# Hybrid block step with gated heads, pooling, spatial gating and feed-forward

A Trainium2 kernel in Tile, and a series of changes to it. Each change is traced through the code, then its result is given.

The kernel normalises ten 128-token rows in `z` with `scale_row`, transposes them on PE into "sd" PSUM banks, and modulates each column block into float32r high and low parts, `uT[k][g]`, for three token groups. `dense` forms a projection in an "mm" bank from three matmuls per `k` (high by high, high by low, low by high), and ScalarE evicts the k, v and q results into "s" slots of SBUF. The gates, the four heads, the pooling and spatial branches and the feed-forward part follow, with DRAM scratch between phases. In the first part the engine handles are wrapped in `Pinned`, so those instructions keep their program order, while later work may be reordered once its operands and slots are ready. Semaphores come from the tracked accesses of each tile, and a slot or bank is given back after the last access to its tile.

## The kernel

This version passes the check below. Parts that the changes do not touch are left out, as marked.

~~~python
from contextlib import ExitStack
import concourse.bass as bass
import concourse.tile as tile
from concourse import mybir
from concourse._compat import with_exitstack
F32 = mybir.dt.float32
F32R = mybir.dt.float32r
AF = mybir.ActivationFunctionType
ALU = mybir.AluOpType
PSUM = bass.MemoryType.PSUM
DRAM = bass.MemoryType.DRAM
P = 128
D = 1024
KT = D // P
NSAMP = 1024
T = 1280
NT = T // P
GROUPS = ((0, 512), (512, 512), (1024, 256))
H = 4
EPS = 1e-6
POOL_WINDOWS = (2, 4, 8, 16)
GRID_W = 64
GRID_H = NSAMP // GRID_W
PCW = NSAMP + 256
NFF = 32
NTMP, NRAW, NHL = 5, 2, 3
POOL_LO = (2, 5)
I_XP, I_SU, I_Q, I_K, I_V, I_O, I_BR = 0, 4, 8, 12, 16, 20, 24
C_COND, C_BA, C_G1, C_G2, C_PS, C_GS, C_GM, NCOLS = 0, 16, 32, 40, 48, 52, 56, 60
class Pinned:
    def __init__(self, tc, eng):
        self.tc, self.eng = tc, eng
    def __getattr__(self, op):
        def run(*args, **kw):
            return self.tc.keep_in_program_order(getattr(self.eng, op)(*args, **kw))
        return run
@with_exitstack
def hybrid_step(
    ctx: ExitStack,
    tc: tile.TileContext,
    xs, cols, consts, sel8, w_ada, b_ada, w_in, w_sv, w_gate, bg, m0, w_branch, w_out,
    w_ff1, w_ff2, w_pool, w_sgu, b_sgu, pcnt, state, gfin,
    y_out, st_out, m_out,
):
    nc = tc.nc
    engines = nc.vector, nc.scalar, nc.gpsimd, nc.tensor
    V, A, G, PE = engines
    SP = nc.sync
    cp = ctx.enter_context(tc.tile_pool(name="cp", bufs=1))
    dp = ctx.enter_context(tc.tile_pool(name="dp", bufs=1, space=DRAM))
    pa, pw = ExitStack(), ExitStack()
    sp = pa.enter_context(tc.tile_pool(name="sp", bufs=59))
    wp = pw.enter_context(tc.tile_pool(name="wp", bufs=NRAW))
    tp = pw.enter_context(tc.tile_pool(name="tp", bufs=NTMP))
    pp = pa.enter_context(tc.tile_pool(name="pp", bufs=3, space=PSUM))
    def slot(name, dt=F32R):
        return sp.tile([P, 512], dt, tag="s", name=name)
    def tmp(name, dt=F32):
        return tp.tile([P, 512], dt, tag="t", name=name)
    def ps_mm(name):
        return pp.tile([P, 512], F32, tag="mm", name=name, bufs=3)
    def ps_sd(name):
        return pp.tile([P, 512], F32, tag="sd", name=name, bufs=5)
    def small(shape, name, bufs=4):
        return cp.tile(shape, F32, tag=f"sm{shape[-1]}", name=name, bufs=bufs)
    def fetch_w(src, name):
        raw = wp.tile([P, 1024], F32, tag="raw", name=f"raw_{name}")
        SP.dma_start(raw, src)
        return raw
    def load_w(src, name, raw=None, eng=V):
        raw = fetch_w(src, name) if raw is None else raw
        hi = wp.tile([P, 1024], F32R, tag="hi", name=f"hi_{name}", bufs=NHL)
        lo = wp.tile([P, 1024], F32R, tag="lo", name=f"lo_{name}", bufs=NHL)
        A.copy(hi, raw)
        eng.tensor_tensor(lo, raw, hi.bitcast(F32), ALU.subtract)
        return hi, lo
    def split_pair(name):
        parts = []
        for g in (0, 1):
            hi, lo = slot(f"{name}h{g}"), slot(f"{name}l{g}")
            parts.append((hi, lo))
        c = slot(f"{name}c")
        parts.append((c[:, 0:256], c[:, 256:512]))
        return parts
    def split_part(name, g):
        if g < 2:
            return slot(f"{name}h{g}"), slot(f"{name}l{g}")
        c = slot(f"{name}c")
        return c[:, 0:256], c[:, 256:512]
    def put_split(part, val):
        hi, lo = part
        V.tensor_copy(hi, val)
        V.tensor_tensor(lo, val, hi.bitcast(F32), ALU.subtract)
    def dense(ps, w, acts, g, ks=range(KT)):
        n = GROUPS[g][1]
        whi, wlo = w
        for k in ks:
            ahi, alo = acts[k][g]
            s = slice(k * P, (k + 1) * P)
            PE.matmul(ps[:, :n], whi[:, s], ahi, start=k == 0, stop=False)
            PE.matmul(ps[:, :n], whi[:, s], alo, start=False, stop=False)
            PE.matmul(ps[:, :n], wlo[:, s], ahi, start=False, stop=k == KT - 1)
    def rstd_of(ssq, n, name):
        r = small([P, 16], f"rs_{name}")
        V.tensor_scalar(r[:, :n], ssq, 1.0 / n_of[name[0]], EPS, ALU.mult, ALU.add)
        G.tensor_tensor(r[:, :n], r[:, :n], neghalf[:, :n], ALU.pow)
        return r
    n_of = {"x": D, "f": D, "v": 512, "h": P}
    ccol = cp.tile([P, NCOLS], F32, name="ccol")
    shl = cp.tile([P, KT, 4], F32R, name="shl")
    z = cp.tile([P, 10 * D], F32, name="z")
    cp.tile([P, 24], F32, name="pad1")
    cst = cp.tile([P, 3 * P + 2], F32, name="cst")
# ... lines 114 to 117 left out
    neghalf = cp.tile([P, 16], F32, name="neghalf")
    V.memset(neghalf, -0.5)
    a1 = cp.tile([P, KT, 2], F32, name="a1")
    sh1 = cp.tile([P, KT, 2], F32, name="sh1")
    scr_ya = dp.tile([2, H, P, T], F32, name="scr_ya")
    scr_yb = dp.tile([2, H, P, T], F32, name="scr_yb")
    scr_yc = dp.tile([2, H, P, T], F32, name="scr_yc")
    scr_u = [[dp.tile([P, 512], F32, name=f"scr_u{g}{k}") for k in range(KT)] for g in range(2)]
    scr_mod = dp.tile([2, 4 * D], F32, name="scr_mod")
    xt = [z[:, i * D : (i + 1) * D] for i in range(NT)]
    for i in range(4):
        SP.dma_start(xt[i], xs[i])
    def norm_rows(x, n, name):
        sq = small([P, 2], f"sq_{name}")
        for hf in (0, 1):
            junk = tmp(f"junk_{name}{hf}")
            A.activation(junk, x[:, hf * 512 : hf * 512 + 512], AF.Square, accum_out=sq[:, hf : hf + 1])
        s1 = small([P, 1], f"s1_{name}")
        V.tensor_tensor(s1, sq[:, 0:1], sq[:, 1:2], ALU.add)
        return rstd_of(s1, 1, name)
    def transpose_cols(src, g, k, name):
        ps = ps_sd(f"pt_{name}{g}_{k}")
        for i in range(GROUPS[g][1] // P):
            PE.transpose(ps[:, i * P : (i + 1) * P], src[i][:, k * P : (k + 1) * P], ident)
        return ps
    def modulate_cols(dst, ps, g, k, a, sh, name):
        n, j = GROUPS[g][1], 1 if g == 2 else 0
        val = tmp(f"val_{name}{g}_{k}")
        A.activation(val[:, :n], ps[:, :n], AF.Identity, bias=sh[:, k, j : j + 1], scale=a[:, k, j : j + 1])
        if g < 2:
            A.dma_start(scr_u[g][k], val)
        part = split_part(f"{name}{k}", g)
        put_split(part, val[:, :n])
        dst[k].append(part)
    def scale_row(i):
        r = norm_rows(xt[i], 1, f"x{i}")
        V.tensor_scalar(xt[i], xt[i], r[:, 0:1], None, ALU.mult)
    ada = {}
    for b in (0, 2, 1, 3):
        if b == 1:
            raw_k0 = fetch_w(w_in[I_K], "k0")
        for k in range(KT):
            ada[b, k] = slot(f"wa{b}_{k}", F32)
            SP.dma_start(ada[b, k], w_ada[k * P : (k + 1) * P, b * 512 : (b + 1) * 512])
    raw_v0 = fetch_w(w_in[I_V], "v0")
    for i in range(4, 8):
        SP.dma_start(xt[i], xs[i])
    wg = [slot(f"wg{i}", F32)[:, 0:400].rearrange("p (k c) -> p k c", c=100) for i in range(2)]
    for i in range(2):
        SP.dma_start(wg[i], w_gate[:, 4 * i : 4 * i + 4, :])
    for i in (8, 9):
        SP.dma_start(xt[i], xs[i])
    scond = cp.tile([P, KT, 2], F32, name="scond")
    cview = ccol[:, C_COND : C_COND + 16].rearrange("p (k j) -> p k j", j=2)
    A.activation(scond, cview, AF.Sigmoid)
    V.tensor_tensor(scond, scond, cview, ALU.mult)
    sh0 = cp.tile([P, KT, 4], F32R, name="sh0")
    V.memset(sh0.bitcast(F32), 0.0)
    V.tensor_copy(shl[:, :, 0:2], scond)
    V.tensor_tensor(shl[:, :, 2:4], scond, shl[:, :, 0:2].bitcast(F32), ALU.subtract)
    V.tensor_copy(sh0[:, :, 0:2], scond)
    bav = ccol[:, C_BA : C_BA + 16].unsqueeze(2).to_broadcast([P, 16, 2])
    g1v = ccol[:, C_G1 : C_G1 + 8].unsqueeze(2).to_broadcast([P, 8, 2])
    uT = [[] for _ in range(KT)]
    mrows = [wp.tile([P, 1024], F32, tag=t, name=f"mrow_{t}", bufs=NHL) for t in ("hi", "lo")]
    pms, los = {}, []
    def mod_split(b, ks=range(KT), behind=2):
        if b not in pms:
            pms[b] = ps_sd(f"pm{b}")
        pm = pms[b]
        for k in ks:
            wh, wl = slot(f"wah{b}_{k}"), slot(f"wal{b}_{k}")
            A.copy(wh, ada[b, k])
            (G if k in POOL_LO else V).tensor_tensor(wl, ada[b, k], wh.bitcast(F32), ALU.subtract)
            PE.matmul(pm[0:4, :], shl[:, k, :], wh, start=k == 0, stop=False)
            los.append((k, wl))
            while los and (k == KT - 1 or los[0][0] <= k - behind):
                k2, w2 = los.pop(0)
                PE.matmul(pm[0:4, :], sh0[:, k2, :], w2, start=False, stop=k2 == KT - 1)
    def cols_done(b, pmv):
        half = b % 2
        kk = slice(half * 4, half * 4 + 4)
        dst = sh1 if b < 2 else a1
        V.tensor_tensor(dst[:, kk, :], pmv, bav[:, b * 4 : b * 4 + 4, :], ALU.add)
        if b >= 2:
            V.scalar_tensor_tensor(a1[:, kk, :], a1[:, kk, :], 1.0, g1v[:, kk, :], ALU.add, ALU.mult)
    def mod_cols(b):
        mrow = mrows[b // 2][0:4, 0:512]
        A.copy(mrow, pms[b][0:4, :])
        pmc = ps_mm(f"pmc{b}")
        pmv = pmc[:, 0:8].rearrange("p (c j) -> p c j", j=2)
        for c in range(4):
            PE.matmul(pmv[:, c, :], mrow[:, c * P : (c + 1) * P], cst[0:4, 3 * P : 3 * P + 2], start=True, stop=True)
        cols_done(b, pmv)
    def mod_direct(b):
        pmc = ps_mm(f"pmc{b}")
        pmv = pmc[:, 0:8].rearrange("p (c j) -> p c j", j=2)
        for k in range(KT):
            for c in range(4):
                PE.matmul(
                    pmv[:, c, :], ada[b, k][:, c * P : (c + 1) * P], scond[:, k, :],
                    start=k == 0 and c == 0, stop=k == KT - 1 and c == 3)
        cols_done(b, pmv)
    V, A, G, PE = (Pinned(tc, e) for e in engines)
    u0 = [None] * KT
    def tr(k):
        u0[k] = transpose_cols(xt[0:4], 0, k, "u")
    def mc(k):
        modulate_cols(uT, u0[k], 0, k, a1, sh1, "u")
    for i in range(4):
        scale_row(i)
    mod_direct(0)
    tr(0)
    tr(1)
    tr(2)
    mod_direct(2)
    mod_split(1, (0, 1, 2, 3))
    w_k0 = load_w(None, "k0", raw_k0)
    mc(0)
    ps_k0 = ps_mm("p_k00")
    mod_split(1, (4, 5))
    mc(1)
    tr(3)
    dense(ps_k0, w_k0, uT, 0, (0,))
    mod_split(1, (6, 7))
    mc(2)
    tr(4)
    dense(ps_k0, w_k0, uT, 0, (1,))
    mod_cols(1)
    mod_split(3, (0, 1))
    mc(3)
    tr(5)
    dense(ps_k0, w_k0, uT, 0, (2,))
    mod_split(3, (2, 3))
    tr(6)
    dense(ps_k0, w_k0, uT, 0, (3,))
    mod_split(3, (4, 5))
    w_v0 = load_w(None, "v0", raw_v0)
    mod_split(3, (6, 7))
    ps_v0 = ps_mm("p_v00")
    dense(ps_v0, w_v0, uT, 0, (0, 1, 2))
    mod_cols(3)
    dense(ps_v0, w_v0, uT, 0, (3,))
    scale_row(4)
    for k in (4, 5, 6, 7):
        mc(k)
        if k == 4:
            tr(7)
        if k > 4:
            scale_row(k)
        dense(ps_k0, w_k0, uT, 0, (k,))
        dense(ps_v0, w_v0, uT, 0, (k,))
    begun = {"k0": (w_k0, ps_k0), "v0": (w_v0, ps_v0)}
    V, A, G, PE = engines
    wgh = wp.tile([P, KT, 100], F32R, tag="hi", name="wg_hi", bufs=NHL)
    wgl = wp.tile([P, KT, 100], F32R, tag="lo", name="wg_lo", bufs=NHL)
    for i in range(2):
        ks = slice(4 * i, 4 * i + 4)
        tc.keep_in_program_order(A.copy(wgh[:, ks], wg[i]))
        tc.keep_in_program_order(V.tensor_tensor(wgl[:, ks], wg[i], wgh[:, ks].bitcast(F32), ALU.subtract))
    for g in (1, 2):
        if g == 2:
            scale_row(8)
            scale_row(9)
        t0, n = GROUPS[g]
        for k in range(KT):
            modulate_cols(uT, transpose_cols(xt[t0 // P : (t0 + n) // P], g, k, "u"), g, k, a1, sh1, "u")
    bgt = cp.tile([36, 2], F32, name="bgt")
    m0t = cp.tile([36, 1], F32, name="m0t")
    sel = cp.tile([100, 8], F32, name="sel")
    G.dma_start(bgt, bg)
    G.dma_start(m0t, m0)
    G.dma_start(sel, sel8)
    R36 = 36
    zr = [z[0:R36, i * T : (i + 1) * T] for i in range(6)]
    for g in range(3):
        t0, n = GROUPS[g]
        pg = ps_sd(f"pg{g}")
        for k in range(KT):
            ahi, alo = uT[k][g]
            PE.matmul(pg[0:100, :n], wgh[:, k, :], ahi, start=k == 0, stop=False)
            PE.matmul(pg[0:100, :n], wgh[:, k, :], alo, start=False, stop=False)
            PE.matmul(pg[0:100, :n], wgl[:, k, :], ahi, start=False, stop=k == KT - 1)
        A.activation(zr[0][:, t0 : t0 + n], pg[0:36, :n], AF.Identity, bias=bgt[:, 0:1], scale=1.0)
        V.tensor_copy(zr[1][:, t0 : t0 + n], pg[64:100, :n])
    def chunks(ap):
        return ap.rearrange("p (c t) -> p c t", t=P)
    zi, zf, z2, z3, z4, z5 = zr
    V.tensor_scalar(zf, zf, bgt[:, 1:2], None, ALU.add)
    A.activation(z2, zf, AF.Abs)
    A.activation(z2, z2, AF.Exp, scale=-1.0)
    V.tensor_scalar(z3, z2, 1.0, None, ALU.add)
    A.activation(z4, z3, AF.Ln)
    V.scalar_tensor_tensor(z5, z3, -1.0, z2, ALU.add, ALU.subtract)
    V.reciprocal(z3, z3)
    V.tensor_tensor(z5, z5, z3, ALU.mult)
    V.tensor_tensor(z4, z4, z5, ALU.subtract)
    V.scalar_tensor_tensor(zf, zf, 0.0, z4, ALU.min, ALU.subtract)
    G.memset(z4, 1.0)
    G.memset(chunks(z4)[0:32, :, 0:1], 0.0)
    G.memset(chunks(z4)[32:36, :, 127:128], 0.0)
    rev = slice(None, None, -1)
    V.tensor_tensor_scan(z2[0:32], z4[0:32], zf[0:32], 0.0, ALU.mult, ALU.add)
    V.tensor_tensor_scan(z2[32:36, rev], z4[32:36, rev], zf[32:36, rev], 0.0, ALU.mult, ALU.add)
    for lo_, hi_, smp in ((0, NSAMP, True), (NSAMP, T, False)):
        ini = m0t if smp else None
        V.tensor_tensor_scan(
            z3[0:32, lo_:hi_], zf[0:32, lo_:hi_], zi[0:32, lo_:hi_],
# ... lines 326 to 329 left out
    bL = cp.tile([R36, NT], F32, name="bL")
    mnew = cp.tile([R36, NT], F32, name="mnew")
    mprev = cp.tile([R36, NT], F32, name="mprev")
# ... lines 333 to 346 left out
    bm = cp.tile([R36, NT], F32, name="bm")
    V.tensor_tensor(bm, bL, mnew, ALU.subtract)
    dec = cp.tile([R36, NT], F32, name="dec")
    V.tensor_tensor(dec, bm, mprev, ALU.add)
    A.activation(dec, dec, AF.Exp)
    V.tensor_tensor(zi, zi, z2, ALU.subtract)
    V.tensor_tensor(z2, z2, z3, ALU.subtract)
    A.activation(z5, z3, AF.Exp, scale=-1.0)
    V.tensor_tensor(chunks(z4), chunks(zi), bm.unsqueeze(2).to_broadcast([R36, NT, P]), ALU.add)
    A.activation(z4, z4, AF.Exp)
    gcol = cp.tile([P, 3, NT, 8], F32, name="gcol")
    for qi, src in enumerate((zi, z5, z4)):
        pc = ps_sd(f"pc{qi}")
        pcv = pc[:, 0 : NT * R36].rearrange("p (c j) -> p c j", j=R36)
# ... lines 361 to 364 left out
    GC, EM, EWS = (gcol[:, i] for i in range(3))
    dsel = tmp("dsel")[0:R36, 0:160].rearrange("p (q j c) -> p q j c", q=2, j=8)
    for qi, src in enumerate((dec, mprev)):
        V.tensor_tensor(
            dsel[:, qi], src.unsqueeze(1).to_broadcast([R36, 8, NT]),
# ... lines 370 to 374 left out
    dmb = cp.tile([P, 2, 8, NT], F32, name="dmb")
# ... lines 376 to 378 left out
    for g in range(3):
        t0, n = GROUPS[g]
        r = slot(f"rhl{g}")
        V.memset(r.bitcast(F32), 0.0)
        V.tensor_copy(r[0:36, :n], z2[:, t0 : t0 + n])
        V.tensor_tensor(r[64:100, :n], z2[:, t0 : t0 + n], r[0:36, :n].bitcast(F32), ALU.subtract)
        rhl.append(r)
    selr = cp.tile([100, 8], F32R, name="selr")
    V.tensor_copy(selr, sel)
    macc = []
    def mod_piece(i, raw):
# ... lines 390 to 393 left out
        SP.dma_start(raw, w_ada[k * P : (k + 1) * P, 2048 + b * 512 : 2048 + (b + 1) * 512])
        for j in range(2):
            if k == 0:
                V.tensor_scalar(acc[j], raw, scond[:, k, j : j + 1], None, ALU.mult)
            else:
                V.scalar_tensor_tensor(acc[j], raw, scond[:, k, j : j + 1], acc[j], ALU.mult, ALU.add)
        if k < 7:
            return
        bt = tmp2(f"bt{b}")[0:1, :]
        G.dma_start(bt, b_ada[0:1, 2048 + b * 512 : 2048 + (b + 1) * 512])
        for j in range(2):
            G.partition_all_reduce(acc[j], acc[j], P, bass.bass_isa.ReduceOp.add)
            G.tensor_tensor(acc[j][0:1, :], acc[j][0:1, :], bt, ALU.add)
            G.dma_start(scr_mod[j : j + 1, b * 512 : (b + 1) * 512], acc[j][0:1, :])
    knat = z[:, 0:1280].rearrange("p (c t) -> p c t", t=P)
    vaug = z[:, 1280:2570].rearrange("p (c t) -> p c t", t=129)
    vs = z[:, 2570:5150].rearrange("p (c d t) -> p c d t", d=2, t=129)
    S = z[:, 5150:7730].rearrange("p (c d t) -> p c d t", d=2, t=129)
    so = z[:, 7730:9010]
    hn2 = [z[:, 9010 + i * 512 : 9522 + i * 512].rearrange("p (c t) -> p c t", t=P) for i in range(2)]
    def proj(idx, name, evict, eng=V):
        w, ps = begun.pop(name, (None, None))
        w = w or load_w(w_in[idx], name, eng=eng)
        for g in range(3):
            if ps is None or g > 0:
                ps = ps_mm(f"p_{name}{g}")
                dense(ps, w, uT, g)
            evict(g, ps)
    def head_proj(h):
        tiles = {}
        kq = slot(f"kq{h}", F32)
        for nm, idx, sc in (("k", I_K, float(P) ** -0.5), ("v", I_V, 1.0), ("q", I_Q, 1.0)):
            lst = tiles[nm] = []
            def ev(g, ps):
                n = GROUPS[g][1]
                if g == 2 and nm != "v":
                    t = kq[:, 0:256] if nm == "k" else kq[:, 256:512]
                else:
                    t = slot(f"{nm}T{h}_{g}", F32)
                A.activation(t[:, :n], ps[:, :n], AF.Copy, scale=sc)
                lst.append(t)
            proj(idx + h, f"{nm}{h}", ev)
        return tiles["k"], tiles["v"], tiles["q"]
    def head(h, kT, vT, qT):
        for g in range(3):
            t0, n = GROUPS[g]
            c0, ncn = t0 // P, n // P
            ps = ps_sd(f"tk{h}_{g}")
            for c in range(ncn):
                PE.transpose(ps[:, c * P : (c + 1) * P], kT[g][:, c * P : (c + 1) * P], ident)
            A.copy(knat[:, c0 : c0 + ncn, :], chunks(ps[:, :n]))
            ps = ps_sd(f"tv{h}_{g}")
            for c in range(ncn):
                PE.transpose(ps[:, c * P : (c + 1) * P], vT[g][:, c * P : (c + 1) * P], ident)
            A.copy(vaug[:, c0 : c0 + ncn, 0:P], chunks(ps[:, :n]))
            for d in range(2):
                e = EWS[:, c0 : c0 + ncn, d * 4 + h].unsqueeze(2).to_broadcast([P, ncn, P])
                V.tensor_tensor(vs[:, c0 : c0 + ncn, d, 0:P], chunks(ps[:, :n]), e, ALU.mult)
        V.memset(vaug[:, :, P : P + 1], 1.0)
        for d in range(2):
            V.tensor_copy(vs[:, :, d, P : P + 1], EWS[:, :, d * 4 + h : d * 4 + h + 1])
        def kv(c, d):
            ps = ps_sd(f"kv{h}_{c}_{d}")
            PE.matmul(ps[:, 0:129], knat[:, c, :], vs[:, c, d, :], start=True, stop=True)
            return ps[:, 0:129]
        def dc(c, d):
            return decb[:, d * 4 + h, c : c + 1]
# ... lines 461 to 467 left out
        for d in range(2):
            c, nx = (8, 9) if d == 0 else (9, 8)
            A.copy(S[:, nx, d, :], kv(c, d))
            V.scalar_tensor_tensor(fin[:, d, :], S[:, nx, d, :], dc(nx, d), kv(nx, d), ALU.mult, ALU.add)
        A.dma_start(st_out[h], fin)
        def ev_o(g, ps):
            t0, n = GROUPS[g]
            A.activation(so[:, t0 : t0 + n], ps[:, :n], AF.Sigmoid)
        ssq = small([P, 16], f"ssq{h}")
        for g in range(3):
            t0, n = GROUPS[g]
            c0, ncn = t0 // P, n // P
            hn = hn2[(3 * h + g) % 2]
# ... lines 481 to 485 left out
            for d in range(2):
# ... lines 487 to 494 left out
                V.tensor_tensor(w[:, :n], w[:, :n], st[:, :n], ALU.mult)
                pw.append(w)
                e = tmp(f"e{h}_{g}_{d}")
                for c in range(ncn):
                    s = slice(c * P, (c + 1) * P)
                    A.activation(
                        e[:, s], rb[:, s], AF.Exp, bias=mpb[:, d * 4 + h, c0 + c : c0 + c + 1], scale=1.0)
                V.tensor_tensor(e[:, :n], e[:, :n], qT[g][:, :n], ALU.mult)
                qw.append(e)
            for cl in range(ncn):
                c = c0 + cl
# ... lines 506 to 508 left out
                for d in range(2):
                    inter = not (c == 8 and d == 0) and not (c == 9 and d == 1)
                    PE.matmul(pvv[:, d, :], pw[d][:, s], vaug[:, c, :], start=True, stop=not inter)
                    if inter:
# ... lines 513 to 517 left out
                V.reciprocal(den, den)
                A.activation(hn[:, cl, :], pvv[:, 0, 0:P], AF.Copy, scale=den[:, 0, :])
                V.scalar_tensor_tensor(hn[:, cl, :], pvv[:, 1, 0:P], den[:, 1, :], hn[:, cl, :], ALU.mult, ALU.add)
                A.activation(vs[:, c, 0, 0:P], hn[:, cl, :], AF.Square, accum_out=ssq[:, c : c + 1])
            r = rstd_of(ssq[:, c0 : c0 + ncn], ncn, f"h{h}_{g}")
            if g == 0:
                proj(I_O + h, f"o{h}", ev_o)
            ps = ps_sd(f"th{h}_{g}")
            for cl in range(ncn):
                A.activation(hn[:, cl, :], hn[:, cl, :], AF.Copy, scale=r[:, cl : cl + 1])
                PE.transpose(ps[:, cl * P : (cl + 1) * P], hn[:, cl, :], ident)
            yc = tmp(f"yc{h}_{g}")
# ... lines 530 to 542 left out
    vsq = cp.tile([P, NT, 2], F32, name="vsq")
    for q in range(2):
        wq = [load_w(w_sv[q, hf], f"sv{q}_{hf}", eng=G) for hf in range(2)]
        for i in range(NT):
            g, o = (i * P) // 512, (i * P) % 512
            if q == 0:
                vn.append(slot(f"vn{i}", F32))
            ps = ps_mm(f"sv{q}_{i}")
            for k in range(KT):
                whi, wlo = wq[k // 4]
                s = slice((k % 4) * 256, (k % 4 + 1) * 256)
                uh, ul = uT[k][g]
                PE.matmul(ps[:, :256], uh[:, o : o + P], whi[:, s], start=k == 0, stop=False)
                PE.matmul(ps[:, :256], ul[:, o : o + P], whi[:, s], start=False, stop=False)
                PE.matmul(ps[:, :256], uh[:, o : o + P], wlo[:, s], start=False, stop=k == KT - 1)
            A.copy(vn[i][:, q * 256 : (q + 1) * 256], ps[:, :256])
            A.activation(ps[:, 256:512], ps[:, :256], AF.Square, accum_out=vsq[:, i, q : q + 1])
    vs1 = small([P, 16], "vs1")[:, :NT]
    V.reduce_sum(vs1, vsq, axis=mybir.AxisListType.X)
    r = rstd_of(vs1, NT, "v")
    for i in range(NT):
        V.tensor_scalar(vn[i], vn[i], r[:, i : i + 1], None, ALU.mult)
    def zs(i, n=1):
        return z[:, i * 512 : (i + n) * 512]
# ... lines 567 to 575 left out
    def pool_project(gi):
        def ev_xp(g, ps):
            t = slot(f"xp{gi}_{g}", F32)
            n = GROUPS[g][1]
            A.copy(t[:, :n], ps[:, :n])
            xps[gi].append(t)
        proj(I_XP + gi, f"xp{gi}", ev_xp)
    def pool_window(gi):
        win, xp = POOL_WINDOWS[gi], xps[gi]
# ... lines 585 to 591 left out
        for g in range(2):
            A.copy(A1[:, g * 8 : g * 8 + 8, 8:72], xp[g].rearrange("p (r c) -> p r c", c=64))
        A.copy(E1[:, 8:264], xp[2][:, 0:256])
        def winsum(src, dst, lo_, hi_, at, eng=V):
            w, left, right = 2, 1, 0
            steps = []
            while w <= win:
                steps.append((left, right))
                left = right = w // 2
                w *= 2
            need = []
            a, b = lo_, hi_
            for l, r_ in reversed(steps):
                need.append((a, b, l, r_))
                a, b = a - l, b + r_
            for a, b, l, r_ in reversed(need):
                eng.tensor_tensor(at(dst, a, b), at(src, a - l, b - l), at(src, a + r_, b + r_), ALU.add)
                src, dst = dst, src
            return src
        ca = winsum(A1, A2, 8, 72, lambda t, a, b: t[:, :, a:b], G)
        A.copy(B1[:, 8:24, :], ca[:, :, 8:72])
        rb_ = winsum(B1, B2, 8, 24, lambda t, a, b: t[:, a:b, :])
        V.tensor_tensor(
            rb_[:, 8:24, :], rb_[:, 8:24, :],
            pinv[:, 0:NSAMP].rearrange("p (r c) -> p r c", c=GRID_W), ALU.mult)
        ce = winsum(E1, E2, 8, 264, lambda t, a, b: t[:, a:b], G)
        G.tensor_tensor(ce[:, 8:264], ce[:, 8:264], pinv[:, NSAMP:], ALU.mult)
        for g in range(3):
            n = GROUPS[g][1]
            if g < 2:
                src = rb_[:, 8 + g * 8 : 16 + g * 8, :].rearrange("p r c -> p (r c)")
            else:
                src = ce[:, 8:264]
            (G if g == 2 else V).tensor_tensor(xp[g][:, :n], src, xp[g][:, :n], ALU.subtract)
    def pool_out(gi):
        xp = xps[gi]
        for g in range(3):
            t0, n = GROUPS[g]
            ps = ps_sd(f"pp{gi}_{g}")
            PE.matmul(ps[:, :n], wpt[:, gi, :], xp[g][:, :n], start=True, stop=True)
            part = [tmp(f"ya{gi}_{g}_{i}", F32R)[:, :n] for i in range(2)]
            sc = ccol[:, C_PS + gi : C_PS + gi + 1]
            A.activation(part[0], ps[:, :n], AF.Copy, scale=sc)
            V.scalar_tensor_tensor(part[1], ps[:, :n], sc, part[0].bitcast(F32), ALU.mult, ALU.subtract)
            for i in range(2):
                A.dma_start(scr_ya[i, gi, :, t0 : t0 + n], part[i].bitcast(F32))
    SUMS = {"T1": "B11", "T3": "B12", "T2": "B22", "T4": "B21"}
    def quarter_sums(raw):
        for kk in range(4):
            b11, b21, b12, b22 = raw["B11"][kk], raw["B21"][kk], raw["B12"][kk], raw["B22"][kk]
            if raw is u_raw:
                for t, k, g in ((b11, kk, 0), (b12, kk, 1), (b22, kk + 4, 1), (b21, kk + 4, 0)):
                    SP.dma_start(t, scr_u[g][k])
            for out, x, y in ((b11, b12, b11), (b12, b22, b12), (b22, b22, b11), (b21, b22, b21)):
                V.tensor_tensor(out, x, y, ALU.subtract)
    def split_sum(dst, raw, nm):
        for kk in range(4):
            t = raw[SUMS[nm]][kk]
            if nm == "T2" and kk < 3:
                hi, lo = (six(f"t2{i}{kk}") for i in "hl")
            else:
                hi, lo = slot(f"{nm}h{kk}"), slot(f"{nm}l{kk}")
            A.copy(hi, t)
            V.tensor_tensor(lo, t, hi.bitcast(F32), ALU.subtract)
            dst[nm, kk] = hi, lo
# ... lines 657 to 663 left out
    SP.dma_start(bst, b_sgu.partition_broadcast(P))
    def spatial(ci, between=None):
        mix = []
        for g in range(3):
# ... lines 668 to 679 left out
        def ev_su(g, ps):
            t0, n = GROUPS[g]
            V.tensor_tensor(mix[g][:, :n], mix[g][:, :n], ps[:, :n], ALU.mult)
            part = split_part(f"yb{ci}", g)
            put_split(part, mix[g][:, :n])
            for i in range(2):
                A.dma_start(scr_yb[i, ci, :, t0 : t0 + n], part[i].bitcast(F32))
# ... lines 687 to 705 left out
    def early_sums():
        split_sum(us, u_raw, "T4")
        split_sum(us, u_raw, "T3")
    spatial(3, early_sums)
    pw.close()
    edge = ctx.enter_context(tc.tile_pool(name="edge", bufs=1, side="right"))
    edge.tile([P, 120], F32, name="pad2")
    q1 = ctx.enter_context(tc.tile_pool(name="q1", bufs=1, side="right", reuse_waits="tile"))
    def first4(name, dt=F32R):
        return q1.tile([P, 512], dt, tag="e", name=name, bufs=4)
    def six(name):
        return q1.tile([P, 512], F32R, tag="th", name=name, bufs=6)
    def ring(name, dt=F32R):
        return q1.tile([P, 512], dt, tag="w", name=name, bufs=6)
    def tmp2(name, dt=F32):
        return q1.tile([P, 512], dt, tag="s", name=name, bufs=6)
    def split(raw, name, room=ring):
        hi, lo = room(f"{name}h"), room(f"{name}l")
        A.copy(hi, raw)
        V.tensor_tensor(lo, raw, hi.bitcast(F32), ALU.subtract)
        return hi, lo
    def load_half(src, name):
        raw = first4(f"raw_{name}", F32)
        SP.dma_start(raw, src)
        hi, lo = six(f"hi_{name}"), ring(f"lo_{name}")
        A.copy(hi, raw)
        V.tensor_tensor(lo, raw, hi.bitcast(F32), ALU.subtract)
        return hi, lo
    def product(ps, w, right, ks=range(4), first=True, end=True):
        whi, wlo = w
        for k in ks:
            s = slice(k % 4 * P, k % 4 * P + P)
            ahi, alo = right(k)
            PE.matmul(ps, whi[:, s], ahi, start=first and k == ks[0], stop=False)
            PE.matmul(ps, whi[:, s], alo, start=False, stop=False)
            PE.matmul(ps, wlo[:, s], ahi, start=False, stop=end and k == ks[-1])
    class Pair:
        def __init__(self, name, n, weights, raw, quad, right, context):
            self.name, self.n, self.right_, self.uc = name, n, right, context
            self.a1, self.a2, self.b1, self.b2 = (zs(i) for i in quad)
            self.rooms = {0: (first4,) * 4, 1: (ring, ring, ring, first4)}.get(n, (first4, first4, ring, ring))
            self.raw = []
            for f in range(2):
                r = zs(raw + 2 * f, 2)
                SP.dma_start(r, weights[f])
                self.raw += [r[:, 0:512], r[:, 512:1024]]
        def prod(self, w, nm):
            ps = ps_sd(f"f{nm}_{self.name}")
            product(ps, w, lambda k: self.right_[nm, k])
            return ps
        def context(self, f, w, half, first):
            o = self.pc[:, f * 256 : f * 256 + 256]
            product(o, w, lambda k: self.uc[k], range(half * 4, half * 4 + 4), first=first, end=not first)
            if not first:
                self.context_done(self.hc[:, f * 256 : f * 256 + 256], o)
# ... lines 761 to 770 left out
        def contexts(self):
            a11, a12, a21, a22 = self.raw
            self.pc = ps_mm(f"fc{self.name}")
            self.hc = tmp2(f"hc{self.name}")
            self.context(0, self.w11, 0, True)
            self.context(0, self.w12, 1, False)
            self.context(1, split(a21, f"a21_{self.name}", self.rooms[2]), 0, True)
            self.w22 = split(a22, f"a22_{self.name}", self.rooms[3])
            self.context(1, self.w22, 1, False)
# ... lines 780 to 802 left out
    ORDER = (1, 0, 2)
    scr_g = [[dp.tile([P, T], F32, name=f"scr_g{r}_{d}") for d in range(KT)] for r in range(3)]
    class GatePair(Pair):
        def done(self, t):
            A.activation(t, t, AF.Sigmoid)
        def context_done(self, t, ps):
            A.activation(t, ps, AF.Sigmoid)
        def store(self, r, d):
            for f, (t1, t2) in enumerate(((self.a1, self.a2), (self.b1, self.b2))):
                dst = scr_g[r][d + f]
                A.dma_start(dst[:, 0:512], t1)
                A.dma_start(dst[:, 512:1024], t2)
                A.dma_start(dst[:, 1024:1280], self.hc[:, f * 256 : f * 256 + 256])
    for kk in range(4):
        us["B11", kk], us["B21", kk], us["B22", kk] = uT[kk][0], uT[kk + 4][0], uT[kk + 4][1]
    NGP = 3 * KT // 2
    gates = {}
    def gate_pair(n):
        r, d = ORDER[n // 4], n % 4 * 2
        i = I_BR + r * KT + d
        odd = n % 2
        gates[n] = GatePair(
            f"g{n}", n, (w_in[i], w_in[i + 1]), 8 if odd else 0, (4, 5, 6, 7) if odd else (14, 15, 18, 19), us, [uT[k][2] for k in range(KT)])
# ... lines 826 to 846 left out
    def mg(d, g):
        n = GROUPS[g][1]
        return z[:, zoff[g] + d * n : zoff[g] + (d + 1) * n]
# ... lines 850 to 880 left out
    def bcast_rows(off, name):
        tl = []
        for j in range(2):
            for hf in range(2):
                t = slot(f"{name}{j}{hf}", F32)
                G.dma_start(t, scr_mod[j : j + 1, off + hf * 512 : off + (hf + 1) * 512].partition_broadcast(P))
                tl.append(t)
        return tl
    gt1 = bcast_rows(0, "gt1")
    def out_weights(g, q):
        return [load_half(w_out[q, i // 2][:, i % 2 * 512 : i % 2 * 512 + 512], f"wo{g}{q}_{i}") for i in range(4)]
# ... lines 892 to 901 left out
    a2 = cp.tile([P, KT, 2], F32, name="a2")
    sh2 = cp.tile([P, KT, 2], F32, name="sh2")
# ... lines 904 to 910 left out
    scr_x = [dp.tile([P, D], F32, name=f"scr_x{i}") for i in range(NT)]
    fsq = cp.tile([P, NT, 4], F32, name="fsq")
# ... lines 913 to 982 left out
    NFP = NFF // 2
    scr_h = [dp.tile([P, 4, 512], F32, name=f"scr_h{fp}") for fp in range(NFP)]
    scr_c = [[dp.tile([P, 4, 512], F32, name=f"scr_c{i}{j}") for j in range(NFP // 4)] for i in range(2)]
    scr_s = [dp.tile([P, 4, 512], F32, name=f"scr_s{fp}") for fp in range(NFP)]
    scr_t = [dp.tile([P, 4, 512], F32, name=f"scr_t{fp}") for fp in range(NFP)]
    class FeedPair(Pair):
        def done(self, t):
            A.activation(t, t, AF.Relu)
            A.activation(t, t, AF.Square)
        def context_done(self, t, ps):
            A.activation(t, ps, AF.Relu)
            A.activation(t, t, AF.Square)
# ... lines 995 to 1012 left out
    def second_sums(fp):
        q = [zs(16 + i) for i in range(4)]
        for r in range(2):
            SP.dma_start(zs(16 + 2 * r, 2), w_ff2[2 * fp + r])
        b11, b12, b21, b22 = q
        for out, x, y in ((b11, b12, b11), (b12, b22, b12), (b22, b22, b11), (b21, b22, b21)):
            G.tensor_tensor(out, x, y, ALU.subtract)
        G.dma_start(scr_t[fp], zs(16, 4).rearrange("p (q c) -> p q c", c=512))
    pairs = {}
    def feed_pair(fp):
        odd = fp % 2
        pairs[fp] = FeedPair(
            f"{fp}", fp, (w_ff1[2 * fp], w_ff1[2 * fp + 1]), 4 if odd else 0, range(8, 12) if odd else range(12, 16), u2s, u2c)
# ... lines 1026 to 1045 left out
    q2 = pb.enter_context(tc.tile_pool(name="q2", bufs=1, reuse_waits="tile"))
    p2 = pb.enter_context(tc.tile_pool(name="p2", bufs=8, space=PSUM, reuse_waits="tile"))
    gt2 = []
    for j in range(2):
        for hf in range(2):
            t = q2.tile([P, 512], F32, name=f"gt2{j}{hf}")
            G.dma_start(t, scr_mod[j : j + 1, 3 * D + hf * 512 : 3 * D + (hf + 1) * 512].partition_broadcast(P))
            gt2.append(t)
    gf = [q2.tile([P, 512], F32, name=f"gf{hf}") for hf in range(2)]
# ... lines 1055 to 1057 left out
    acc = {nm: [q2.tile([P, 512], F32, name=f"acc{nm}{j}") for j in range(5)] for nm in "UW"}
    PRODUCTS = {
# ... lines 1060 to 1062 left out
    FREE = (0, 2, 16, 18, 12, 14, 4, 6, 8, 10)
    def split2(raw, room):
        hi, lo = room("h"), room("l")
        A.copy(hi, raw)
        V.tensor_tensor(lo, raw, hi.bitcast(F32), ALU.subtract)
        return hi, lo
    def right(src, i, fp):
        if n_ == 0 and fp < len(FREE):
            raw = zs(FREE[fp])
        else:
            raw = q2.tile([P, 512], F32, tag="raw", name=f"r{i}_{fp}r", bufs=3)
        SP.dma_start(raw, src)
        def room(x):
            if n_ == 0 and fp < 3:
                return (first4 if fp < 1 else six)(f"r{i}_{fp}{x}")
            return q2.tile([P, 512], F32R, tag=f"r{x}", name=f"r{i}_{fp}{x}", bufs=NFP)
        return split2(raw, room)
    def left(src, i, fp):
        raw = zs(FREE[fp] + 1) if n_ == 0 and fp < len(FREE) else first4(f"l{i}_{fp}r", F32)
        SP.dma_start(raw, src)
        def room(x):
            if n_ == 0 and fp < 3:
                return (first4, six, ring)[fp](f"l{i}_{fp}{x}")
            return (six if x == "h" else ring)(f"l{i}_{fp}{x}")
        return split2(raw, room)
    def left_context(part, at, i, j):
        if n_ == 0 and j < 2:
            raw = q2.tile([P, 512], F32, tag="raw", name=f"c{i}_{j}r", bufs=3)
        else:
            raw = tmp2(f"c{i}_{j}r")
        SP.dma_start(raw, scr_c[part][j][:, at, :])
        return split2(raw, lambda x: q2.tile([P, 512], F32R, tag=f"c{x}", name=f"c{i}_{j}{x}", bufs=4))
    def gated_add(t, tok, hf):
        gt = gt2[(2 if tok >= 8 else 0) + hf]
        xs_ = xt[tok][:, hf * 512 : hf * 512 + 512]
        V.tensor_tensor(t, t, gt, ALU.mult)
        V.tensor_tensor(xs_, xs_, t, ALU.add)
    def first_half(tok):
        x0 = xt[tok][:, 0:512]
        A.activation(tmp2(f"junk_y{tok}0"), x0, AF.Square, accum_out=fsq[:, tok, 0:1])
        V.tensor_scalar(fsq[:, tok, 2:3], fsq[:, tok, 0:1], 1.0 / D, EPS, ALU.mult, ALU.add)
        V.tensor_tensor(x0, x0, gf[0], ALU.mult)
# ... lines 1105 to 1115 left out
    def evict(i, j, ps):
        U, W = acc["U"][j], acc["W"][j]
        if i == 1:
            A.copy(U, ps)
        elif i == 2:
            t = tmp2(f"c11_{j}")
            V.tensor_tensor(t, U, ps, ALU.add)
            gated_add(t, R1[j], 0)
            first_half(R1[j])
        elif i == 6:
            V.tensor_tensor(U, U, ps, ALU.add)
        elif i == 7:
            V.tensor_tensor(W, U, ps, ALU.add)
        elif i == 4:
            t = tmp2(f"c21_{j}")
            V.tensor_tensor(t, W, ps, ALU.subtract)
            gated_add(t, R2[j], 0)
            first_half(R2[j])
        elif i == 5:
            V.tensor_tensor(U, U, ps, ALU.add)
            V.tensor_tensor(W, W, ps, ALU.add)
            gated_add(W, R2[j], 1)
            finish_rows(R2[j], False)
            gated_add(U, R1[j], 1)
        else:
            t = tmp2(f"c12_{j}")
            V.tensor_tensor(t, ps, gt2[(2 if R1[j] >= 8 else 0) + 1], ALU.mult)
            x1 = xt[R1[j]][:, 512:1024]
            V.tensor_tensor(x1, x1, t, ALU.add)
            finish_rows(R1[j], True)
    for n_, i in enumerate((1, 2, 6, 7, 4, 5, 3)):
        scr, at, part, cols_ = PRODUCTS[i]
        banks = [p2.tile([P, 512], F32, tag="b", name=f"w{i}_{j}", bufs=8) for j in range(5)]
        rt = []
        def times(j, fp, lhs, o):
            (h_, l_), (rh, rl) = lhs, rt[fp]
            s = slice(o, o + P)
            PE.matmul(banks[j], h_[:, s], rh, start=fp == 0, stop=False)
            PE.matmul(banks[j], l_[:, s], rh, start=False, stop=False)
            PE.matmul(banks[j], h_[:, s], rl, start=False, stop=fp == NFP - 1)
        lc = []
        def context_rows(j):
            for fp in range(4 * j, 4 * j + 4):
                times(4, fp, lc[j], fp % 4 * P)
# ... lines 1160 to 1178 left out
def _layout(inputs):
# ... lines 1180 to 1183 left out
    def col(v, n):
        return v.reshape(n, P).T
# ... lines 1186 to 1193 left out
    a["consts"] = np.concatenate(
        [
# ... lines 1196 to 1198 left out
            np.tile(np.eye(2, dtype=np.float32), (64, 1)),
# ... lines 1200 to 1232 left out
    def inv(n, win):
        t = np.arange(n)
        cnt = np.clip(t + win - win // 2, 0, n) - np.clip(t - win // 2, 0, n)
        return (np.float32(1.0) / cnt.astype(np.float32)).astype(np.float32)
# ... lines 1237 to 1242 left out
_INS = [
# ... lines 1244 to 1246 left out
_OUTS = [((NT, P, D), "y"), ((H, P, 2, 129), "st"), ((2, 4, 1), "m")]
def kernel(**inputs):
# ... lines 1249 to 1254 left out
    for name in _INS:
        arrays[f"in_{name}"] = a[name]
        args.append(nc.dram_tensor(f"in_{name}", a[name].shape, mybir.dt.from_np(a[name].dtype), kind="ExternalInput").ap())
    for shape, name in _OUTS:
        args.append(nc.dram_tensor(f"out_{name}", shape, F32, kind="ExternalOutput").ap())
# ... lines 1260 to 1269 left out
~~~

## The check

Each version is built for the chip and then run in the instruction-level simulator with its race detector on. The run must end, and the outputs must be finite and agree with the reference within bounds. A version can fail by a data race (a PSUM bank conflict among them), a semaphore race, a deadlock, NaN or inf, wrong values, a read of memory that it has not written, or a refusal by the build. The simulator fills memory that was never written with NaN and refuses most reads of bytes that still belong to an earlier tile. Tile gives a tile its slot at its first write; tiles of one tag take their slots in the order in which the code first writes them, while other ready work may be reordered; a deadlock over slots is found when the kernel is built.

## Change 1, to the kernel above

~~~diff
--- before.py
+++ after.py
@@ -145,7 +145,7 @@
         val = tmp(f"val_{name}{g}_{k}")
         A.activation(val[:, :n], ps[:, :n], AF.Identity, bias=sh[:, k, j : j + 1], scale=a[:, k, j : j + 1])
         if g < 2:
-            A.dma_start(scr_u[g][k], val)
+            nc.gpsimd.dma_start(scr_u[g][k], val)
         part = split_part(f"{name}{k}", g)
         put_split(part, val[:, :n])
         dst[k].append(part)
@@ -219,11 +219,12 @@
                     start=k == 0 and c == 0, stop=k == KT - 1 and c == 3)
         cols_done(b, pmv)
     V, A, G, PE = (Pinned(tc, e) for e in engines)
-    u0 = [None] * KT
-    def tr(k):
-        u0[k] = transpose_cols(xt[0:4], 0, k, "u")
-    def mc(k):
-        modulate_cols(uT, u0[k], 0, k, a1, sh1, "u")
+    u0 = {}
+    def tr(k, g=0):
+        t0, n = GROUPS[g]
+        u0[g, k] = transpose_cols(xt[t0 // P : (t0 + n) // P], g, k, "u")
+    def mc(k, g=0):
+        modulate_cols(uT, u0[g, k], g, k, a1, sh1, "u")
     for i in range(4):
         scale_row(i)
     mod_direct(0)
@@ -258,30 +259,47 @@
     dense(ps_v0, w_v0, uT, 0, (0, 1, 2))
     mod_cols(3)
     dense(ps_v0, w_v0, uT, 0, (3,))
-    scale_row(4)
-    for k in (4, 5, 6, 7):
-        mc(k)
-        if k == 4:
-            tr(7)
-        if k > 4:
-            scale_row(k)
-        dense(ps_k0, w_k0, uT, 0, (k,))
-        dense(ps_v0, w_v0, uT, 0, (k,))
-    begun = {"k0": (w_k0, ps_k0), "v0": (w_v0, ps_v0)}
-    V, A, G, PE = engines
+    mc(4)
+    tr(7)
+    scale_row(6)
+    mc(5)
+    scale_row(7)
+    steps = [(g, k) for g in range(3) for k in range(KT)]
+    begun = {"k0": (w_k0, []), "v0": (w_v0, [])}
+    kq0 = slot("kq0", F32)
+    def evict_kqv(nm, h, g, ps, kq):
+        n = GROUPS[g][1]
+        if g == 2 and nm != "v":
+            t = kq[:, 0:256] if nm == "k" else kq[:, 256:512]
+        else:
+            t = slot(f"{nm}T{h}_{g}", F32)
+        A.activation(t[:, :n], ps[:, :n], AF.Copy, scale=float(P) ** -0.5 if nm == "k" else 1.0)
+        return t
+    for at, (g, k) in enumerate(steps):
+        if (g, k) < (0, 4):
+            continue
+        if (g, k) == (1, 1):
+            scale_row(8)
+            scale_row(9)
+        if at + 4 < len(steps):
+            tr(steps[at + 4][1], steps[at + 4][0])
+        if at + 2 < len(steps):
+            mc(steps[at + 2][1], steps[at + 2][0])
+        if k == 0:
+            begun["k0"][1].append(evict_kqv("k", 0, g - 1, ps_k0, kq0))
+            begun["v0"][1].append(evict_kqv("v", 0, g - 1, ps_v0, kq0))
+            ps_k0, ps_v0 = ps_mm(f"p_k0{g}"), ps_mm(f"p_v0{g}")
+        dense(ps_k0, w_k0, uT, g, (k,))
+        dense(ps_v0, w_v0, uT, g, (k,))
+    begun["k0"][1].append(evict_kqv("k", 0, 2, ps_k0, kq0))
+    begun["v0"][1].append(evict_kqv("v", 0, 2, ps_v0, kq0))
     wgh = wp.tile([P, KT, 100], F32R, tag="hi", name="wg_hi", bufs=NHL)
     wgl = wp.tile([P, KT, 100], F32R, tag="lo", name="wg_lo", bufs=NHL)
     for i in range(2):
         ks = slice(4 * i, 4 * i + 4)
-        tc.keep_in_program_order(A.copy(wgh[:, ks], wg[i]))
-        tc.keep_in_program_order(V.tensor_tensor(wgl[:, ks], wg[i], wgh[:, ks].bitcast(F32), ALU.subtract))
-    for g in (1, 2):
-        if g == 2:
-            scale_row(8)
-            scale_row(9)
-        t0, n = GROUPS[g]
-        for k in range(KT):
-            modulate_cols(uT, transpose_cols(xt[t0 // P : (t0 + n) // P], g, k, "u"), g, k, a1, sh1, "u")
+        A.copy(wgh[:, ks], wg[i])
+        V.tensor_tensor(wgl[:, ks], wg[i], wgh[:, ks].bitcast(F32), ALU.subtract)
+    V, A, G, PE = engines
     bgt = cp.tile([36, 2], F32, name="bgt")
     m0t = cp.tile([36, 1], F32, name="m0t")
     sel = cp.tile([100, 8], F32, name="sel")
@@ -412,27 +430,20 @@
     so = z[:, 7730:9010]
     hn2 = [z[:, 9010 + i * 512 : 9522 + i * 512].rearrange("p (c t) -> p c t", t=P) for i in range(2)]
     def proj(idx, name, evict, eng=V):
-        w, ps = begun.pop(name, (None, None))
-        w = w or load_w(w_in[idx], name, eng=eng)
+        w = load_w(w_in[idx], name, eng=eng)
         for g in range(3):
-            if ps is None or g > 0:
-                ps = ps_mm(f"p_{name}{g}")
-                dense(ps, w, uT, g)
+            ps = ps_mm(f"p_{name}{g}")
+            dense(ps, w, uT, g)
             evict(g, ps)
     def head_proj(h):
         tiles = {}
-        kq = slot(f"kq{h}", F32)
-        for nm, idx, sc in (("k", I_K, float(P) ** -0.5), ("v", I_V, 1.0), ("q", I_Q, 1.0)):
+        kq = kq0 if h == 0 else slot(f"kq{h}", F32)
+        for nm, idx in (("k", I_K), ("v", I_V), ("q", I_Q)):
+            if f"{nm}{h}" in begun:
+                tiles[nm] = begun[f"{nm}{h}"][1]
+                continue
             lst = tiles[nm] = []
-            def ev(g, ps):
-                n = GROUPS[g][1]
-                if g == 2 and nm != "v":
-                    t = kq[:, 0:256] if nm == "k" else kq[:, 256:512]
-                else:
-                    t = slot(f"{nm}T{h}_{g}", F32)
-                A.activation(t[:, :n], ps[:, :n], AF.Copy, scale=sc)
-                lst.append(t)
-            proj(idx + h, f"{nm}{h}", ev)
+            proj(idx + h, f"{nm}{h}", lambda g, ps: lst.append(evict_kqv(nm, h, g, ps, kq)))
         return tiles["k"], tiles["v"], tiles["q"]
     def head(h, kT, vT, qT):
         for g in range(3):
~~~

The change interleaves the transposes, modulation and k0/v0 products of all three groups, evicts those products early through `evict_kqv`, and issues the `scr_u` stores from `nc.gpsimd`. Two things are to be checked: whether every row `xt[0]` to `xt[9]` passes through `scale_row` before a `tr` reads it, and whether each `ps_k0` and `ps_v0` is evicted complete before its "mm" bank is written again.

`scale_row` multiplies `xt[i]` in place by that row's `r[:, 0:1]`, and `modulate_cols` later applies only `a1` and `sh1`. The calls in the new code are `for i in range(4)`, then `scale_row(6)` and `scale_row(7)` before the loop, then `scale_row(8)` and `scale_row(9)` at `(g, k) == (1, 1)`, where `at` is 9. The first `tr` of group 2 falls at `at` 12, so rows 8 and 9 are in time. The first `tr` of group 1 falls at `at` 4 and reads `xt[4]` to `xt[7]`. Rows 6 and 7 are scaled by then; the removed lines held the only calls for rows 4 and 5.

Each accumulator gets eight `dense` steps, the last with `stop=k == KT - 1`. Its `evict_kqv` stands after them and before the next `ps_mm`, and `pmc3` has left the third bank. The evictions are complete.

For every `k`, columns 0 to 255 of `uT[k][1]` and `scr_u[1][k]` therefore come from unnormalised rows, and tokens 512 to 767 are computed from wrong inputs.

Verdict: it gives wrong values.

Result: the version gave wrong values.

~~~text
output 0 (1, 256, 1024): relative error 3.295e-06 (under 2e-2 is asked for); farthest at (0, 93, 123): 0.48937341570854187 for 0.4894926846027374
output 1 (1, 1024, 1024): relative error 2.551e-02 (under 2e-2 is asked for); farthest at (0, 669, 378): 2.3598077297210693 for 1.6820201873779297
output 2 (1, 1, 2, 4, 128, 128): relative error 2.629e-06 (under 2e-2 is asked for); farthest at (0, 0, 0, 3, 79, 32): -1.108210563659668 for -1.1082167625427246
output 3 (1, 1, 2, 4, 128): relative error 1.973e-06 (under 2e-2 is asked for); farthest at (0, 0, 0, 3, 67): 1.5052423477172852 for 1.5052485466003418
output 4 (1, 1, 2, 4): relative error 6.447e-07 (under 2e-2 is asked for); farthest at (0, 0, 0, 3): 2.277061939239502 for 2.277060031890869
~~~

## Change 2, to the kernel above

~~~diff
--- before.py
+++ after.py
@@ -219,11 +219,12 @@
                     start=k == 0 and c == 0, stop=k == KT - 1 and c == 3)
         cols_done(b, pmv)
     V, A, G, PE = (Pinned(tc, e) for e in engines)
-    u0 = [None] * KT
-    def tr(k):
-        u0[k] = transpose_cols(xt[0:4], 0, k, "u")
-    def mc(k):
-        modulate_cols(uT, u0[k], 0, k, a1, sh1, "u")
+    u0 = {}
+    def tr(k, g=0):
+        t0, n = GROUPS[g]
+        u0[g, k] = transpose_cols(xt[t0 // P : (t0 + n) // P], g, k, "u")
+    def mc(k, g=0):
+        modulate_cols(uT, u0[g, k], g, k, a1, sh1, "u")
     for i in range(4):
         scale_row(i)
     mod_direct(0)
@@ -267,21 +268,29 @@
             scale_row(k)
         dense(ps_k0, w_k0, uT, 0, (k,))
         dense(ps_v0, w_v0, uT, 0, (k,))
-    begun = {"k0": (w_k0, ps_k0), "v0": (w_v0, ps_v0)}
-    V, A, G, PE = engines
+    begun = {"k0": (w_k0, [ps_k0]), "v0": (w_v0, [ps_v0])}
+    for g in (1, 2):
+        if g == 2:
+            scale_row(8)
+            scale_row(9)
+        for k in range(4):
+            tr(k, g)
+        ps1 = [ps_mm(f"p_{nm}{g}") for nm in ("k0", "v0")]
+        for k in range(KT):
+            mc(k, g)
+            if k < 4:
+                tr(k + 4, g)
+            for (w, pss), ps in zip(begun.values(), ps1):
+                dense(ps, w, uT, g, (k,))
+                if k == 0:
+                    pss.append(ps)
     wgh = wp.tile([P, KT, 100], F32R, tag="hi", name="wg_hi", bufs=NHL)
     wgl = wp.tile([P, KT, 100], F32R, tag="lo", name="wg_lo", bufs=NHL)
     for i in range(2):
         ks = slice(4 * i, 4 * i + 4)
-        tc.keep_in_program_order(A.copy(wgh[:, ks], wg[i]))
-        tc.keep_in_program_order(V.tensor_tensor(wgl[:, ks], wg[i], wgh[:, ks].bitcast(F32), ALU.subtract))
-    for g in (1, 2):
-        if g == 2:
-            scale_row(8)
-            scale_row(9)
-        t0, n = GROUPS[g]
-        for k in range(KT):
-            modulate_cols(uT, transpose_cols(xt[t0 // P : (t0 + n) // P], g, k, "u"), g, k, a1, sh1, "u")
+        A.copy(wgh[:, ks], wg[i])
+        V.tensor_tensor(wgl[:, ks], wg[i], wgh[:, ks].bitcast(F32), ALU.subtract)
+    V, A, G, PE = engines
     bgt = cp.tile([36, 2], F32, name="bgt")
     m0t = cp.tile([36, 1], F32, name="m0t")
     sel = cp.tile([100, 8], F32, name="sel")
@@ -412,12 +421,10 @@
     so = z[:, 7730:9010]
     hn2 = [z[:, 9010 + i * 512 : 9522 + i * 512].rearrange("p (c t) -> p c t", t=P) for i in range(2)]
     def proj(idx, name, evict, eng=V):
-        w, ps = begun.pop(name, (None, None))
-        w = w or load_w(w_in[idx], name, eng=eng)
+        w = load_w(w_in[idx], name, eng=eng)
         for g in range(3):
-            if ps is None or g > 0:
-                ps = ps_mm(f"p_{name}{g}")
-                dense(ps, w, uT, g)
+            ps = ps_mm(f"p_{name}{g}")
+            dense(ps, w, uT, g)
             evict(g, ps)
     def head_proj(h):
         tiles = {}
~~~

The change runs the k0 and v0 products of groups 1 and 2 inside the pinned section, and makes `proj` always load weights and compute all three groups. Two things are to be checked: whether the accumulators `ps_k0`, `ps_v0` and `ps1` can all obtain and release "mm" banks with `bufs=3`, and whether head 0 receives complete K and V from `proj` without using `begun`.

After `pmc0` and `pmc2` the "mm" tag is first written in the order `p_k00`, `pmc1`, `p_v00`, `pmc3`, then `p_k01`, `p_v01`, `p_k02`, `p_v02`. `cols_done` has read `pmc3` before group 1, so `p_k01` can take that bank. No line reads the lists in `begun`, so an accumulator's last access is its own `dense` at `k` 7. `p_k00` and `p_v00` end with group 0 and leave their banks for `p_v01` and `p_k02`; `p_k01` ends with group 1 and leaves its bank for `p_v02`. Every such wait points at `cols_done` or at an earlier matmul in PE's pinned order, so three banks serve. Each new tile opens with `start=k == 0`, which clears what the old one left of the written-bits.

For head 0, `proj` calls `load_w(w_in[idx], name, eng=eng)` on the same `w_in[I_K]` and `w_in[I_V]`. `dense(ps, w, uT, g)` covers all eight `k` for each of three groups, and `mc` appended `uT[k]` in the order 0, 1, 2. `evict(g, ps)` follows each group, so K and V are complete; the early products are only redundant.

Verdict: it passes the check.

Result: the version passed the check.

## Change 3, on top of change 2

~~~diff
--- before.py
+++ after.py
@@ -268,22 +268,36 @@
             scale_row(k)
         dense(ps_k0, w_k0, uT, 0, (k,))
         dense(ps_v0, w_v0, uT, 0, (k,))
-    begun = {"k0": (w_k0, [ps_k0]), "v0": (w_v0, [ps_v0])}
+    begun = {"k0": (w_k0, []), "v0": (w_v0, [])}
+    kq0 = slot("kq0", F32)
+    def evict_kqv(nm, h, g, ps, kq):
+        n = GROUPS[g][1]
+        if g == 2 and nm != "v":
+            t = kq[:, 0:256] if nm == "k" else kq[:, 256:512]
+        else:
+            t = slot(f"{nm}T{h}_{g}", F32)
+        A.activation(t[:, :n], ps[:, :n], AF.Copy, scale=float(P) ** -0.5 if nm == "k" else 1.0)
+        return t
     for g in (1, 2):
         if g == 2:
             scale_row(8)
             scale_row(9)
         for k in range(4):
             tr(k, g)
-        ps1 = [ps_mm(f"p_{nm}{g}") for nm in ("k0", "v0")]
+        mc(0, g)
+        mc(1, g)
+        begun["k0"][1].append(evict_kqv("k", 0, g - 1, ps_k0, kq0))
+        begun["v0"][1].append(evict_kqv("v", 0, g - 1, ps_v0, kq0))
+        ps_k0, ps_v0 = ps_mm(f"p_k0{g}"), ps_mm(f"p_v0{g}")
         for k in range(KT):
-            mc(k, g)
             if k < 4:
                 tr(k + 4, g)
-            for (w, pss), ps in zip(begun.values(), ps1):
-                dense(ps, w, uT, g, (k,))
-                if k == 0:
-                    pss.append(ps)
+            if k < 6:
+                mc(k + 2, g)
+            dense(ps_k0, w_k0, uT, g, (k,))
+            dense(ps_v0, w_v0, uT, g, (k,))
+    begun["k0"][1].append(evict_kqv("k", 0, 2, ps_k0, kq0))
+    begun["v0"][1].append(evict_kqv("v", 0, 2, ps_v0, kq0))
     wgh = wp.tile([P, KT, 100], F32R, tag="hi", name="wg_hi", bufs=NHL)
     wgl = wp.tile([P, KT, 100], F32R, tag="lo", name="wg_lo", bufs=NHL)
     for i in range(2):
~~~

The change evicts the k0 and v0 accumulators into SBUF tiles inside the pinned section through `evict_kqv`, and runs `mc` two steps ahead of `dense`. Two things are to be checked: whether the tiles `tr` writes ahead of `mc` fit the five "sd" banks, and whether the "s" slots hold `kq0` and the evicted tiles beside those `head_proj` allocates again for head 0.

For groups 1 and 2, `tr(k, g)` for `k` 0 to 3 writes four "sd" banks, and `mc(0, g)` and `mc(1, g)` read two of them. Each loop step up to `k` 3 adds one tile with `tr(k + 4, g)` and reads one with `mc(k + 2, g)`, so three are unread at most there. Steps 4 and 5 read the last two, so the next group starts with none. The peak is four unread tiles against five banks, and a `tr` that waits for a bank waits only for an earlier ScalarE read in pinned order, in `mc` or `mod_cols`.

`uT` takes 16 + 16 + 8 = 40 "s" slots, `wg` two until its copies, and the evictions six: two `kT`, three `vT` and `kq0`. That is 48 of 59. Each eviction needs a finished accumulator and one of these slots, and it precedes the `ps_mm` that reuses the bank. No line reads the six tiles, so each slot returns after its activation. `head_proj` then needs eight for head 0; with `uT` and three `rhl` that is 51, and another head's eight make 59.

Verdict: it passes the check.

Result: the version passed the check.

## Change 4, on top of change 2

~~~diff
--- before.py
+++ after.py
@@ -421,10 +421,14 @@
     so = z[:, 7730:9010]
     hn2 = [z[:, 9010 + i * 512 : 9522 + i * 512].rearrange("p (c t) -> p c t", t=P) for i in range(2)]
     def proj(idx, name, evict, eng=V):
-        w = load_w(w_in[idx], name, eng=eng)
+        w, started = begun.pop(name, (None, []))
+        w = w or load_w(w_in[idx], name, eng=eng)
         for g in range(3):
-            ps = ps_mm(f"p_{name}{g}")
-            dense(ps, w, uT, g)
+            if g < len(started):
+                ps = started[g]
+            else:
+                ps = ps_mm(f"p_{name}{g}")
+                dense(ps, w, uT, g)
             evict(g, ps)
     def head_proj(h):
         tiles = {}
~~~

The change makes `proj` take the accumulators already stored in `begun` for k0 and v0 and evict them, instead of computing those groups again. Two things are to be checked: whether the six accumulators can obtain "mm" banks with `bufs=3` when their evictions stand in `proj`, and whether the first writes of head 0's "s" tiles can come in code order after those of `uT`.

When group 1 starts, `ps_k0` and `ps_v0` hold two of the three "mm" banks, and `pmc3`, already read by `cols_done`, gives its bank to group 1's k0 accumulator. All six accumulators now have a reader, `evict(g, ps)` in `proj`, and keep their banks until it has run. The v0 `dense` of group 1 at `k` 0 makes the fourth claim on three banks.

The first of those evictions is `ev` with `g` 0. It writes `slot(f"{nm}T{h}_{g}", F32)`, an "s" tile whose first write the code places after all 40 `uT` slots. First writes of a tag keep code order, so it cannot go ahead, although 59 slots are enough in number. The part `uT[5][1]` comes from `mc(5, 1)`, which reads what `tr(5, 1)` writes in step `k` 1. In PE's pinned order that stands behind the v0 matmul of step 0.

The matmul waits for a bank, the bank for `ev`, `ev` for the `uT` first writes, and those for a transpose behind the matmul. The circle closes and the build deadlocks.

Verdict: it deadlocks.

Result: the version deadlocked.

~~~text
DeadlockException: Deadlock detected!
Tile raw_k1_1654 (needed by I-1655, InstDMACopy from kernel.py::68) is waiting for a slot of tag 'raw' of pool 'wp' (bufs=2); all of that tag's slots are held by raw_o0_1386, raw_q0_1114.
Tile p_v01_640 (needed by I-656, InstMatmult from kernel.py::35) is waiting for a slot of tag 'mm' of pool 'pp' (bufs=3); all of that tag's slots are held by p_k00_357, p_k01_639, p_v00_497.
If the tiles on a line above must be live at the same time, raise bufs= for their tag or give some of them another tag.
  line 1271, in kernel: with tile.TileContext(nc, schedule_with_timeline_sim=True) as tc:
~~~

## Change 5, on top of change 3

~~~diff
--- before.py
+++ after.py
@@ -435,25 +435,22 @@
     so = z[:, 7730:9010]
     hn2 = [z[:, 9010 + i * 512 : 9522 + i * 512].rearrange("p (c t) -> p c t", t=P) for i in range(2)]
     def proj(idx, name, evict, eng=V):
-        w = load_w(w_in[idx], name, eng=eng)
+        w, ps = begun.pop(name, (None, None))
+        w = w or load_w(w_in[idx], name, eng=eng)
         for g in range(3):
-            ps = ps_mm(f"p_{name}{g}")
-            dense(ps, w, uT, g)
+            if ps is None or g > 0:
+                ps = ps_mm(f"p_{name}{g}")
+                dense(ps, w, uT, g)
             evict(g, ps)
     def head_proj(h):
         tiles = {}
-        kq = slot(f"kq{h}", F32)
-        for nm, idx, sc in (("k", I_K, float(P) ** -0.5), ("v", I_V, 1.0), ("q", I_Q, 1.0)):
+        kq = kq0 if h == 0 else slot(f"kq{h}", F32)
+        for nm, idx in (("k", I_K), ("v", I_V), ("q", I_Q)):
+            if f"{nm}{h}" in begun:
+                tiles[nm] = begun[f"{nm}{h}"][1]
+                continue
             lst = tiles[nm] = []
-            def ev(g, ps):
-                n = GROUPS[g][1]
-                if g == 2 and nm != "v":
-                    t = kq[:, 0:256] if nm == "k" else kq[:, 256:512]
-                else:
-                    t = slot(f"{nm}T{h}_{g}", F32)
-                A.activation(t[:, :n], ps[:, :n], AF.Copy, scale=sc)
-                lst.append(t)
-            proj(idx + h, f"{nm}{h}", ev)
+            proj(idx + h, f"{nm}{h}", lambda g, ps: lst.append(evict_kqv(nm, h, g, ps, kq)))
         return tiles["k"], tiles["v"], tiles["q"]
     def head(h, kT, vT, qT):
         for g in range(3):
~~~

The change makes `head_proj` use the k0 and v0 tiles evicted earlier and the existing `kq0` for head 0, and routes other evictions through `evict_kqv`. Two things are to be checked: whether the lists in `begun` hold all three groups in order, with `kq0` serving both K and Q, and whether the 59 "s" slots suffice while these tiles live until `head` reads them.

`begun` collects its tiles at three places: group 0 after `mc(1, g)` with `g` 1, group 1 after `mc(1, g)` with `g` 2, and group 2 after the loop. Each list thus holds groups 0, 1, 2 in order. For head 0 `continue` skips `proj` for K and V. `evict_kqv` puts K's group 2 into `kq0[:, 0:256]`, and Q's into columns 256 to 511 of the same tile because `kq = kq0 if h == 0`. For `q0`, `begun.pop` gives `(None, None)`, so weights are loaded and every group gets its own `ps_mm`. The lambda is called inside the same `proj` call, so `nm`, `lst` and `kq` are still that pass's.

At the last `evict_kqv` of the pinned section the "s" tag holds at most 40 `uT` slots, two `wg` and the six kept tiles, 48 of 59. `wg` leaves after `wgh` and `wgl` are written. Then three `rhl` and two `qT` tiles give 40 + 3 + 6 + 2 = 51. Eight for the following head make exactly 59, so head 0's tiles can stay until `head` has read them.

Verdict: it passes the check.

Result: the version passed the check.

## Change 6, on top of change 2

~~~diff
--- before.py
+++ after.py
@@ -268,7 +268,16 @@
             scale_row(k)
         dense(ps_k0, w_k0, uT, 0, (k,))
         dense(ps_v0, w_v0, uT, 0, (k,))
-    begun = {"k0": (w_k0, [ps_k0]), "v0": (w_v0, [ps_v0])}
+    begun = {"k0": (w_k0, []), "v0": (w_v0, [])}
+    kq0 = slot("kq0", F32)
+    def evict_kqv(nm, h, g, ps, kq):
+        n = GROUPS[g][1]
+        if g == 2 and nm != "v":
+            t = kq[:, 0:256] if nm == "k" else kq[:, 256:512]
+        else:
+            t = slot(f"{nm}T{h}_{g}", F32)
+        A.activation(t[:, :n], ps[:, :n], AF.Copy, scale=float(P) ** -0.5 if nm == "k" else 1.0)
+        return t
     for g in (1, 2):
         if g == 2:
             scale_row(8)
@@ -421,10 +430,14 @@
     so = z[:, 7730:9010]
     hn2 = [z[:, 9010 + i * 512 : 9522 + i * 512].rearrange("p (c t) -> p c t", t=P) for i in range(2)]
     def proj(idx, name, evict, eng=V):
-        w = load_w(w_in[idx], name, eng=eng)
+        w, started = begun.pop(name, (None, []))
+        w = w or load_w(w_in[idx], name, eng=eng)
         for g in range(3):
-            ps = ps_mm(f"p_{name}{g}")
-            dense(ps, w, uT, g)
+            if g < len(started):
+                ps = started[g]
+            else:
+                ps = ps_mm(f"p_{name}{g}")
+                dense(ps, w, uT, g)
             evict(g, ps)
     def head_proj(h):
         tiles = {}
~~~

The change starts the lists in `begun` empty, defines `kq0` and `evict_kqv`, and makes `proj` evict accumulators from `begun` where its list has an entry for the group. Two things are to be checked: whether `started[g]` is the accumulator of group `g` for k0 and v0, and whether the accumulators held until `proj` can obtain "mm" banks with `bufs=3`.

The lists start empty, and `pss.append(ps)` runs at `k` 0 of groups 1 and 2 only. So `started[0]` is group 1's accumulator, `started[1]` is group 2's, and group 2 is recomputed. Groups 0 and 1 of K and V would get another group's product. That fault would show only in a run, and the build has to schedule the banks first.

No line evicts `ps_k0` and `ps_v0`, so their banks return after `dense` at `k` 7 of group 0. With the bank `pmc3` left, three are free for the k0 and v0 accumulators of group 1 and the k0 one of group 2. All three keep them until `evict(g, ps)` in `proj`. The v0 `dense` of group 2 at `k` 0 needs a fourth.

The first eviction writes an "s" tile, `slot(f"{nm}T{h}_{g}", F32)`, whose first write comes in code order after every `uT` slot. `uT[5][2]` needs `mc(5, 2)`, which needs `tr(5, 2)`, and that stands in step `k` 1 behind the waiting matmul in PE's pinned order. Bank, eviction, slot turn and transpose wait in a circle, a deadlock.

Verdict: it deadlocks.

Result: the version deadlocked.

~~~text
DeadlockException: Deadlock detected!
Tile raw_k1_1705 (needed by I-1706, InstDMACopy from kernel.py::68) is waiting for a slot of tag 'raw' of pool 'wp' (bufs=2); all of that tag's slots are held by raw_o0_1437, raw_q0_1165.
Tile p_v02_801 (needed by I-813, InstMatmult from kernel.py::35) is waiting for a slot of tag 'mm' of pool 'pp' (bufs=3); all of that tag's slots are held by p_k01_640, p_k02_800, p_v01_641.
If the tiles on a line above must be live at the same time, raise bufs= for their tag or give some of them another tag.
  line 1280, in kernel: with tile.TileContext(nc, schedule_with_timeline_sim=True) as tc:
~~~
